# A change to a kernel

A Trainium2 kernel in raw Bass. Each change is traced through the code before it is run; then its result is given, and at the end why.

## The inputs

From the reference program:

~~~python
D_MODEL = 1024
BATCH = 1
SEQ = 512
DEPTH = 2
DEC_BATCH = 8
DEC_SEQ = 1
PAST_LEN = 512
PAGE_SIZE = 128
N_A_LAYERS = DEPTH // 2
N_B_LAYERS = DEPTH - N_A_LAYERS
SSM_EXPAND = 2
SSM_WIDTH = SSM_EXPAND * D_MODEL
SSM_GROUP = 16
SSM_GROUPS = SSM_WIDTH // SSM_GROUP
SSM_STATE = 64
SSM_CHUNK = 128
DT_MIN = 0.001
DT_MAX = 0.1
HEAD_DIM = 64
N_HEADS = D_MODEL // HEAD_DIM
ATTN_WIDTH = N_HEADS * HEAD_DIM
DILATION_GROUPS = ((128, 1), (512, 4), (2048, 16))
N_GROUPS = len(DILATION_GROUPS)
MAX_WINDOW = max(w for w, _ in DILATION_GROUPS)
ALIBI_MAX_EXP = 8.0
RMS_EPS = 1e-6
NEG_INF = -1e30
kernel_name = 'yoco_s5_dilated_alibi_step'
~~~

The reference program's inputs, by name, type and shape:

~~~text
x_prompt: float32 [1, 512, 1024]
x_sample: float32 [8, 1, 1024]
state_s5_re: float32 [1, 8, 128, 64]
state_s5_im: float32 [1, 8, 128, 64]
cache_kv: float32 [8, 512, 2, 16, 64]
a_norm_pre: float32 [1, 1024]
a_w_in: float32 [1, 1024, 4096]
a_lam_re: float32 [1, 128, 64]
a_lam_im: float32 [1, 128, 64]
a_log_dt: float32 [1, 128]
a_b_re: float32 [1, 128, 64, 16]
a_b_im: float32 [1, 128, 64, 16]
a_c_re: float32 [1, 128, 16, 64]
a_c_im: float32 [1, 128, 16, 64]
a_d: float32 [1, 2048]
a_w_glu: float32 [1, 2048, 4096]
a_b_glu: float32 [1, 4096]
a_w_out: float32 [1, 2048, 1024]
a_norm_post: float32 [1, 1024]
kv_norm: float32 [1024]
w_kv: float32 [1024, 2048]
b_norm_pre: float32 [1, 1024]
b_w_in: float32 [1, 1024, 4096]
b_w_out: float32 [1, 1024, 1024]
b_norm_post: float32 [1, 1024]
~~~

## The kernel

This version passes the check below. Parts that the changes do not touch are left out, as marked.

~~~python
import math
from contextlib import ExitStack
import concourse.bass as bass
from concourse import mybir
F32 = mybir.dt.float32
F32R = mybir.dt.float32r
ALU = mybir.AluOpType
ACT = mybir.ActivationFunctionType
AX_X = mybir.AxisListType.X
P = 128
D = 1024
DT = D // P
W2 = 2048
WT = W2 // P
SEQ = 512
NS = 8
# ... lines 17 to 47 left out
class Dense:
    def __init__(self, nc, mem, name, units, first):
        def sem(x):
            return nc.alloc_semaphore(f"{name}_{x}")
        self.nc = nc
        self.mem = mem
# ... lines 54 to 58 left out
        self.unit_read = sem("unit_read")
# ... lines 60 to 63 left out
    def split_hi(self, act, n, s, turn):
        act.wait_ge(self.landed[s], 16 * (turn + 1))
        act.wait_ge(self.unit_read, n + 1)
# ... lines 67 to 71 left out
    def start(self, pe):
        pe.sem_inc(self.unit_read, 2)
        for a in range(2):
            pe.sem_inc(self.acc_free[a], 1)
    def load_first(self, sp, before=None, total=0):
# ... lines 77 to 83 left out
    def split_hi_first(self, act, before=None, total=0):
        for n in range(2):
            act.wait_ge(self.landed[n], 16)
            if before:
                act.wait_ge(before.unit_read, total + n + 1)
            act.activation(self.mem.wh[n][:, :, :], self.mem.raw[n][:, :, :], ACT.Copy).then_inc(self.hi_ready, 1)
    def split_hi_next(self, act, n, before, total):
        act.wait_ge(self.landed[n], 16)
        act.wait_ge(before.unit_read, total + n + 1)
# ... lines 93 to 97 left out
    def wait_tile(self, eng, t):
        eng.wait_ge(self.unit_read, (t + 1) * self.units + 2)
# ... lines 100 to 102 left out
    def products(self, a, s, xh, xl, k0, first, last, wait_block=None):
        nc, mem = self.nc, self.mem
# ... lines 105 to 113 left out
        ins.then_inc(self.unit_read, 1)
    def first_tiles(self, pe, xh, xl, wait_block):
        nc, mem = self.nc, self.mem
# ... lines 117 to 119 left out
        for k in range(8):
            wait_block(k)
            for a in range(2):
# ... lines 123 to 126 left out
                if k == 7:
                    ins.then_inc(self.unit_read, 1)
# ... lines 129 to 157 left out
    mem = Memory(nc)
    o = 0
    mem.ident, o = mem.at("ident", [P, P], o)
    mem.ones, o = mem.at("ones", [P, P], o)
    mem.vec, o = mem.at("vec", [P, NVEC], o)
    mem.cst, o = mem.at("cst", [P, 8], o)
    o = 2048
    mem.xT, o = mem.at("xT", [P, DT, TOK], o)
    mem.acth_at = o
    mem.acth, o = mem.at("act_hi", [P, WT, TOK], o, F32R)
    mem.actl_at = o
    mem.actl, o = mem.at("act_lo", [P, WT, TOK], o, F32R)
    mem.ring_at = o
    mem.raw, mem.wh, mem.wl = [], [], []
# ... lines 172 to 179 left out
    mem.rest = o
    return mem
class Norm:
    def __init__(self, nc, mem, name, at):
        def sem(x):
            return nc.alloc_semaphore(f"{name}_{x}")
        self.nc, self.mem, self.name = nc, mem, name
# ... lines 187 to 222 left out
        mem = self.mem
# ... lines 224 to 237 left out
        mem = self.mem
# ... lines 239 to 265 left out
def intake(nc, mem, ten, dram):
    R = mem.rest
    mem.XH, o = mem.at("XH", [P, 2, NP, YC], R)
    xh_end = o
    mem.Ct, o = mem.at("Ct", [P, 2, NP, CH], o)
    mem.apow, o = mem.at("apow", [P, L + 1, 2, NP], o)
    mem.kts, o = mem.at("kernel_rows", [P, WT, 2 * P - CH], o)
    mem.p3_at = mem.scan_at = o
    mem.Bt, o = mem.at("Bt", [P, 2, NP, CH], o)
    mem.cb, o = mem.at("cb", [P, L, 2, NP], o)
    U = []
    mem.ux_at = o
# ... lines 278 to 286 left out
    mem.a8, o = mem.at("a8_matrix", [P, 2, 2, NP], o)
# ... lines 288 to 308 left out
    mem.Xs, a = mem.at("Xs", [P, 2, NP, NS], 2048)
    mem.C_early, a = mem.at("c_tab_early", [P, BP, 2, P], a)
    mem.so, a = mem.at("state_out", [P, 2, NS, NP], a)
    mem.srow = [mem.at(f"state_rows{z}", [NP, NS + 1, P], (8192, 2048)[z])[0] for z in range(2)]
# ... lines 313 to 330 left out
    dn = Dense(nc, mem, "u_proj", 1, [w[:, :, cols(n)] for n in range(2)])
    mem.z_proj = nxt = Dense(nc, mem, "z_proj", 1, [w[:, :, W2 + P * n:W2 + P * n + P] for n in range(2)])
    with ExitStack() as ctx:
        def sem(x):
            return nc.alloc_semaphore(f"intake_{x}")
# ... lines 336 to 346 left out
        mem.chunks_stored = chunks_stored = [sem("chunks_stored0"), sem("chunks_stored1")]
# ... lines 348 to 421 left out
        def _(act):
# ... lines 423 to 490 left out
            for i in range(2):
# ... lines 492 to 494 left out
                act.wait_ge(dn.unit_read, WT + i + 1)
# ... lines 496 to 805 left out
def gate_and_scan(nc, mem, ten, dram):
# ... lines 807 to 817 left out
    mem.terms, a = mem.at("couple_terms", [P, 2, 2, BP, NC // 2], a)
    mem.total, a = mem.at("couple_sum", [P, 2, BP, NC // 2], a)
    mem.final_at = a
    terms, total = mem.terms, mem.total
    a, mem.U_early = mem.actl_at + DT * TOK * 4, []
# ... lines 823 to 827 left out
    with ExitStack() as ctx:
        def sem(x):
            return nc.alloc_semaphore(f"scan_{x}")
        dn = mem.z_proj
# ... lines 832 to 906 left out
def outputs(nc, mem, ten, dram):
# ... lines 908 to 925 left out
    mem.glu = nxt = Dense(nc, mem, "glu", 2, [w_glu[:, 8 * n:8 * n + 8, W2:W2 + P] for n in range(2)])
# ... lines 927 to 931 left out
    with ExitStack() as ctx:
        def sem(x):
            return nc.alloc_semaphore(f"outputs_{x}")
        t_full, t_moved = sem("toeplitz_full"), sem("toeplitz_moved")
# ... lines 936 to 943 left out
        mem.states_stored = s_out
# ... lines 945 to 963 left out
        def _(pe):
            def toeplitz(m):
# ... lines 966 to 970 left out
                ins.then_inc(t_full, 1)
            def products(m):
                b, s = m // 2, m % 2
                if b >= 2:
                    pe.wait_ge(U_in[b % 2], 16 * (b // 2))
                if b >= 1:
                    pe.wait_ge(tab, b)
                pe.wait_ge(t_moved, m + 1)
                if m >= 2:
                    pe.wait_ge(y_moved, 2 * m - 2)
                for c in range(4):
                    for e in range(2):
                        g = 8 * s + 2 * c + e
                        nc.tensor.matmul(aux[2 * s + e][0:YC, P * c:P * c + P], U[b][:, g, :], T[b % 2][:, :, CH * g:CH * g + CH],
                                         start=c == 0, stop=False, skip_group_check=True)
                for c in range(4):
                    for z in range(2):
                        for e in range(2):
                            q = slice(64 * e, 64 * e + 64)
                            ins = nc.tensor.matmul(aux[2 * s + e][0:YC, P * c:P * c + P], mem.XH[q, z, 4 * m + c, :],
                                                   C8[b][q, 4 * s + c, z, :], start=False, stop=z == 1, skip_group_check=True)
                            if c == 3 and z == 1:
                                ins.then_inc(y_full, 1)
            def state_rows(r):
                pe.wait_ge(ended, r // 3 + 1)
                for i, at in enumerate((0, P, 1024 - P)):
                    z, n = divmod(3 * r + i, NS + 1)
                    nc.tensor.transpose(acc[1][0:NP, at:at + P],
                                        so[:, z, n - 1, :] if n else mem.XH[:, z, :, NC], mem.ident[:, :])
            def rows(m):
                pe.wait_ge(y_moved, 2 * m + 2)
                if m:
                    pe.wait_ge(gel, m)
                if m > 10:
                    pe.wait_ge(s_free, m - 10)
                if m >= 10:
                    state_rows(m - 10)
                nc.tensor.transpose(acc[1][:, 255 + SEQ:256 + TOK], Yt[m % 2][NC:C_LAST, 0, :], mem.ident[NC:C_LAST, NC:C_LAST])
                for j in range(L):
                    ins = nc.tensor.transpose(acc[1][:, 256 + NC * j:256 + NC * j + NC], Yt[m % 2][0:NC, j, :],
                                              mem.ident[0:NC, 0:NC])
                ins.then_inc(r_full, 1)
            toeplitz(0)
            for m in range(WT):
                if m + 1 < WT:
                    toeplitz(m + 1)
                products(m)
                if m:
                    rows(m - 1)
            rows(WT - 1)
            nxt.start(pe)
            nxt.early_tile(pe, mem.acth, mem.actl, lambda k: pe.wait_ge(lo_r, k + 3))
        @block.scalar
        def _(act):
            def copy_t(m):
                act.wait_ge(t_full, m + 1)
                if m >= 4:
                    act.wait_ge(y_full, 2 * m - 6)
                act.activation(T[m // 2 % 2][:, :, P * (m % 2):P * (m % 2) + P],
                               acc[0][:, :].rearrange("p (j k) -> p j k", j=L), ACT.Copy).then_inc(t_moved, 1)
            def copy_y(m):
                if m >= 2:
                    act.wait_ge(r_full, m - 1)
                for h in range(2):
                    act.wait_ge(y_full, 2 * m + h + 1)
                    act.activation(Yt[m % 2][:, :, :].rearrange("n j (c e o) -> n e j c o", e=2, o=CH)[:, h, :, :, :],
                                   aux[2 * (m % 2) + h][0:YC, :].rearrange("n (c j o) -> n j c o", c=4, j=L),
                                   ACT.Copy).then_inc(y_moved, 1)
            def gelu(m):
                act.wait_ge(r_full, m + 1)
                act.wait_ge(lo_r, m + 1)
                act.activation(yt[m % 2][:, :], columns(acc[1]), ACT.Gelu_apprx_tanh).then_inc(gel, 1)
                act.wait_ge(gel, m + 1)
                act.activation(mem.acth[:, m, :], yt[m % 2][:, :], ACT.Copy).then_inc(hi_r, 1)
            def copy_state_rows(r):
                act.wait_ge(r_full, r + 11)
                rows, at = srow[r // 3], 3 * (r % 3)
                act.activation(rows[:, at:at + 2, :],
                               acc[1][0:NP, 0:2 * P].rearrange("p (s m) -> p s m", m=P), ACT.Copy)
                act.activation(rows[:, at + 2, :], acc[1][0:NP, 1024 - P:1024], ACT.Copy).then_inc(s_free, 1)
            copy_t(0)
            for m in range(WT):
# ... lines 1053 to 1058 stand in the diff
                    copy_state_rows(m - 11)
            nxt.split_hi_first(act)
            gelu(WT - 1)
            copy_state_rows(WT - 11)
            nxt.split_hi(act, 2, 0, 1)
        @block.vector
        def _(v):
            v.sem_inc(lo_r, 2)
            v.sem_inc(mul, 1)
            def build(b):
                if b >= 3:
                    v.wait_ge(y_full, 4 * b - 4)
                c_table(mem, v, b, t1, t2, C8[b], mul, b - 1)
                v.sem_inc(tab, 1)
                if b == 1:
                    couple(mem, v, mem.a8, NB - 1, 0, 1, mem.terms, mem.total, chain, 0)
            count = [0]
            def link(ins):
                count[0] += 1
                ins.then_inc(fin, 1)
                v.wait_ge(fin, count[0])
            def final(z):
                hr, hi = (mem.XH[:, y, :, C_FIRST:C_LAST].rearrange("p c s -> p s c") for y in range(2))
                x, y, op = ((hr, hi, ALU.subtract), (hi, hr, ALU.add))[z]
                ar = mem.apow[:, 1, 0, :].unsqueeze(1).broadcast_to([P, NS, NP])
                ai = mem.apow[:, 1, 1, :].unsqueeze(1).broadcast_to([P, NS, NP])
                v.tensor_tensor(so[:, z, :, :], x, ar, ALU.mult)
                link(v.tensor_tensor(s2[:, :, :], y, ai, ALU.mult))
                link(v.tensor_tensor(so[:, z, :, :], so[:, z, :, :], s2[:, :, :], op))
                link(v.tensor_tensor(so[:, z, :, :], so[:, z, :, :], mem.Xs[:, z, :, :].rearrange("p c s -> p s c"), ALU.add))
                v.sem_inc(ended, 1)
            def low(m):
                v.wait_ge(hi_r, m + 1)
                v.tensor_tensor(mem.actl[:, m, :], yt[m % 2][:, :], mem.acth[:, m, :].bitcast(F32),
                                ALU.subtract).then_inc(lo_r, 1)
            build(1)
            for b in range(1, NB):
                low(2 * b - 2)
                if b + 1 < NB:
                    build(b + 1)
                if b in (5, 6):
                    final(b - 5)
                low(2 * b - 1)
            for m in range(WT - 2, WT):
                low(m)
def glu(nc, mem, ten, dram):
    o = mem.rest
    mem.yh, o = mem.at("y_hi", [P, WT, TOK], o, F32R)
    mem.yl, o = mem.at("y_lo", [P, WT, TOK], o, F32R)
    mem.glu_end = o
    sg, zt, yt = [], [], []
    for s in range(2):
        for name, l in (("sig", sg), ("z_in", zt), ("y_f32", yt)):
            t, o = mem.at(f"{name}{s}", [P, TOK], o)
            l.append(t)
    w = blocks(ten["a_w_glu"][0, :, :])
    with ExitStack() as ctx:
        def sem(x):
            return nc.alloc_semaphore(f"gate_{x}")
        dn = mem.glu
        w_out = blocks(ten["a_w_out"][0, :, :])
        mem.a_out = nxt = Dense(nc, mem, "a_out", 2, [w_out[:, 8 * n:8 * n + 8, 0:P] for n in range(2)])
        z_in = [sem("z_in0"), sem("z_in1")]
        gated, prod = sem("gated"), sem("product")
        hi_r, lo_r = sem("hi_ready"), sem("lo_ready")
        block = ctx.enter_context(nc.Block())
        @block.sync
        def _(sp):
            def tile(i, s, h, have=0):
                for a in range(have, 2):
                    for u in range(2):
                        at = bass.ds((i + WT) * P - a * W2, P)
                        dn.load(sp, 4 * i + 2 * a + u, u, w[:, 8 * u:8 * u + 8, at])
                sp.wait_ge(prod, i + 1)
                sp.dma_start(zt[s][:, :], dram["z"][cols(i), :]).then_inc(z_in[s], 16)
            sp.sem_inc(prod, 2)
            tile(0, 0, 0, 2)
            paired(sp, 1, WT, tile)
            nxt.load_first(sp, dn, 4 * WT)
            nxt.load_second(sp, [w_out[:, 8 * n:8 * n + 8, P:2 * P] for n in range(2)])
# ... lines 1139 to 1194 left out
def residual(nc, mem, name, dn, ten_w, units, xh, xl, gains, o_at, norm_at, natural=False, next_norm=None,
# ... lines 1196 to 1203 left out
    with ExitStack() as ctx:
        def sem(x):
            return nc.alloc_semaphore(f"{name}_{x}")
# ... lines 1207 to 1316 left out
    mem.kv_norm = Norm(nc, mem, "norm_kv", mem.glu_end + 6 * TOK * 4)
    wk = blocks(ten["w_kv"])
    mem.proj = Dense(nc, mem, "proj", 1, [wk[:, :, cols(n)] for n in range(2)])
    residual(nc, mem, "a_out", mem.a_out, ten["a_w_out"][0, :, :], 2, mem.yh, mem.yl, V_APOST, mem.acth_at, mem.glu_end,
             next_norm=mem.kv_norm, nxt=mem.proj, tokens=(ten["x_prompt"][0, :, :], ten["x_sample"][:, 0, :]))
BQ = 3 * DT
# ... lines 1323 to 1332 left out
def mixer(nc, mem, ten, dram):
# ... lines 1334 to 1339 left out
    vT, qT, S, PT = [], [], [], []
# ... lines 1341 to 1365 left out
    linv, o = mem.at("prob_scale", [P, 8], o)
    scT, o = mem.at("d_scoresT", [P, 3, NS, N_HEADS], o)
    rows, o = mem.at("sample_rows", [P, P], o)
    od, o = mem.at("d_out", [P, DT, NS], o)
    y_s, o = mem.at("gated_sample", [P, DT, NS], o)
    drow, o = mem.at("distance_row", [P, P + 1], o)
    scol, o = mem.at("slope_column", [P, 3], o)
    pick, o = mem.at("sequence_of_row", [P, NS], o)
    st, o = mem.at("d_stats", [P, 4], o)
    prod_at = o
    prod, o = mem.at("d_products", [P, 3, HALF, P], o)
    qrow, _ = mem.at("q_rows", [3 * NS, P], 1408)
    qb = [mem.at(f"q_spread{n}", [P, HALF, 3, P], at)[0]
          for n, at in enumerate((mem.actl_at, mem.actl_at + 3 * TOK * 4, q_at))]
    at, a = mem.at("k_rows0", [P, HALF, 2, P], mem.actl_at + 3 * TOK * 4 + 3 * HALF * P * 4)
    assert a <= mem.actl_at + DT * TOK * 4
    krow = [at, mem.at("k_rows1", [P, HALF, 2, P], vt_at)[0]]
    V = []
    half = 4096
    for n, at in enumerate([x + half * i for i in range(4) for x in (mem.rest, k_end, k_end + 4 * half)] +
                           [s_at, s_at + half, q_at, q_at + half]):
        V.append(mem.at(f"v_rows{n}", [P, D], at)[0])
    a = q_at + 2 * half
    qkz, a = mem.at("qk_new", [P, 3, P], a)
    sc, a = mem.at("d_scores", [P, KEYS], a)
    PTd, a = mem.at("d_probsT", [P, 2, P + 16], a)
    assert a <= s_at
    vnew, a = mem.at("v_new", [NS, D], pt_at)
    diag, a = mem.at("p_new_diagonal", [P, P], a)
    pnew, a = mem.at("p_new", [NS, P + 16], a)
    joined = [mem.at("d_joined0", [P, D], a)[0], mem.at("d_joined1", [P, D], vt_at)[0]]
    assert a + half <= pt_at + 2 * 4 * 3 * P * 4
    raw_at = [near_at, mem.ring_at, mem.ring_at + half, mem.ring_at + 4 * half]
    high_at = [prod_at, mem.ring_at + 2 * half, mem.ring_at + 3 * half, mem.ring_at + 5 * half]
    for at in (mem.acth_at, mem.actl_at):
        for i in range(2):
            raw_at.append(at + DT * TOK * 4 + 2 * half * i)
            high_at.append(at + DT * TOK * 4 + 2 * half * i + half)
    mem.wh.append(mem.at("w_hi2", [P, 8, P], s_at, F32R)[0])
    mem.wl.append(mem.at("w_lo2", [P, 8, P], s_at + half, F32R)[0])
    wo = [mem.at(f"w_out{k}", [P, D], raw_at[k])[0] for k in range(DT)]
    wol = [mem.at(f"w_out_lo{k}", [P, D], raw_at[k], F32R)[0] for k in range(DT)]
    woh = [mem.at(f"w_out_hi{k}", [P, D], high_at[k], F32R)[0] for k in range(DT)]
    xr, a = mem.at("x_rows", [P, 5, D], mem.rest)
    prow = []
    for s in range(2):
        t, a = mem.at(f"y_part{s}", [P, D], a)
        prow.append(t)
    grow, a = mem.at("gain_rows", [P, D], a)
    ysq, a = mem.at("y_squares", [P, D], a)
    ysum, a = mem.at("y_sums", [P, 8], a)
    yroot, a = mem.at("y_roots", [P, 8], a)
    yrstd, a = mem.at("y_rstd", [P, 8], a)
    assert a <= r_end
    ot, _ = mem.at("attn_out", [P, DT, TOK], mem.acth_at)
    kR, _ = mem.at("k_residue", [P, DT, TOK], mem.acth_at)
    zb, _ = mem.at("zb", [P, DT, TOK], mem.actl_at)
    mem.ylo, _ = mem.at("o_lo", [P, DT, TOK], mem.acth_at, F32R)
    mem.yhi, _ = mem.at("o_hi", [P, DT, TOK], mem.actl_at, F32R)
    acc, aux = mem.acc, mem.aux
    bank = [acc[1][:, 0:512], acc[1][:, 512:1024]]
    const = ten["constants"]
    cache = ten["cache_kv"].rearrange("s t z h d -> s t z (h d)")
    wk, wb = blocks(ten["w_kv"]), blocks(ten["b_w_in"][0, :, :])
    token = [0, P, 2 * P, 3 * P, TOK - P]
    order = [0, 1, 2, 4, 3]
    home = [acc[0], acc[1], mem.pair[1], acc[0], acc[1]]
    def weights(t):
        if t < 2 * DT:
            return wk[:, :, cols(t)]
        if t < 2 * DT + BQ:
            f, g = divmod(t - 2 * DT, 3)
            return wb[:, :, cols(DT * g + f)]
        return wb[:, :, cols(BQ + t - 2 * DT - BQ)]
    Q0, Z0 = 2 * DT, 2 * DT + BQ
    def slot_of(t, i):
        return SLOTS * (t - Q0) + i
    def turned_at(t):
        if t < 2:
            return ()
# ... lines 1446 to 1451 stand in the diff
        for u in range(8):
            unit_at[9 * (f + 1) + u] = 8 * f + u
    slot_for = {n: s for s, n in unit_at.items()}
    last_slot = slot_for[UNITS - 1] + LAG + 2
    def acc_of(t):
        f = t - Z0
        if f < 4:
            return 0, DT + 1 + t - Q0
        return (f + 1) % 2, (DT + 1 + BQ + 4 if f % 2 else DT + 1) + (f - 4) // 2
    def unit(n):
        f, r, h = n // 8, n // 2 % 4, n % 2
        return f, h, r, slice(HD * h, HD * h + HD)
    with ExitStack() as ctx:
        def sem(x):
            return nc.alloc_semaphore(f"mix_{x}")
        dn, nm = mem.proj, mem.kv_norm
        kv_ready, t_full, t_moved = sem("kv_ready"), sem("rows_transposed"), sem("rows_moved")
        kv_out, tab_in, kr_ready = sem("kv_stored"), sem("tables_in"), sem("k_residue_ready")
        q_ready, z_raw, z_ready = sem("q_ready"), sem("z_raw"), sem("z_ready")
        s_full, biased, minned = sem("scores"), sem("biased"), sem("row_min")
        exped, scaled, summed = sem("exped"), sem("scaled"), sem("prob_sum")
        p_full, p_moved = sem("probs_transposed"), sem("probs_moved")
        o_full, o_moved = sem("out_full"), sem("out_moved")
        gated, y_hi, y_lo = sem("gated"), sem("y_hi"), sem("y_lo")
        smp_full, smp_moved, new_kv = sem("sample_rows"), sem("sample_rows_moved"), sem("new_kv_stored")
        d_in, qb_in = [sem("d_rows_in0"), sem("d_rows_in1")], [sem("q_spread0"), sem("q_spread1")]
        qr_full, qr_moved, qr_out = sem("q_rows_full"), sem("q_rows_moved"), sem("q_rows_stored")
        multiplied, scored, zeroed, qk = sem("d_multiplied"), sem("d_scored"), sem("q_sample_zeroed"), sem("qk_new")
        c_in, v_in, vn_in = sem("d_constants_in"), [sem(f"v_in{s}") for s in range(NS)], sem("v_new_in")
        d_full, d_min, d_exp, d_norm = sem("d_scores"), sem("d_max"), sem("d_exped"), sem("d_normed")
        dp_full, dp_moved, dp_new = sem("d_probs"), sem("d_probs_moved"), sem("d_new_moved")
        dv_full, dv_moved, do_full = sem("d_values"), sem("d_values_moved"), sem("d_out_full")
        ys_ready, ys_hi, ys_lo = sem("y_sample"), sem("y_sample_hi"), sem("y_sample_lo")
        dve = sem("dve_chain")
        wo_in = [sem(f"w_out_in{k}") for k in range(DT)]
        wo_hi, wo_lo, wo_lo_v = sem("w_out_hi"), sem("w_out_lo_pool"), sem("w_out_lo_dve")
        xr_full, xr_moved, g_in = sem("x_rows_full"), sem("x_rows_moved"), sem("gain_rows_in")
        r_full, r_squared, r_rooted, r_read = sem("y_rows_full"), sem("y_squared"), sem("y_rooted"), sem("y_rows_read")
        r_scaled, r_ready, r_stored = sem("y_scaled"), sem("y_ready"), sem("y_stored")
        block = ctx.enter_context(nc.Block())
        @block.sync
        def _(sp):
            def store_k():
                sp.wait_ge(t_moved, DT)
                out = ten["p_kv"][0, :, 0, :, :].rearrange("(b t) h d -> b t (h d)", b=4)
                for b in range(4):
                    sp.dma_start(out[b], knat[:, b, :]).then_inc(kv_out, 16)
            def store_v():
                sp.wait_ge(t_moved, 3 * DT)
                out = ten["p_kv"][0, :, 1, :, :].rearrange("(b t) (f e) d -> b t f (e d)", b=4, f=DT)
                for b in range(4):
                    sp.dma_start(out[b], vnat[:, :, b, :]).then_inc(kv_out, 16)
            def tables():
                sp.wait_ge(nm.act_lo, 2 * DT)
                sp.dma_start(near[:, :, :], const[:, 0:1024].rearrange("p (r k) -> p r k", r=4)).then_inc(tab_in, 16)
                sp.dma_start(far[:, :, :], const[:, 1024:1280].rearrange("p (g k) -> p g k", g=2)).then_inc(tab_in, 16)
                sp.dma_start(slope[:, :], const[:, 1280:1328]).then_inc(tab_in, 16)
            def store_new_kv(f):
                sp.wait_ge(smp_moved, 1)
                out = ten["s_kv"][:, SEQ - 1, :, :, :].rearrange("s z h d -> z s (h d)")
                for z in range(2):
                    at = NS * (DT * z + f)
                    sp.dma_start(out[z, :, cols(f)], rows[at:at + NS, :]).then_inc(new_kv, 16)
            def decode_rows(m):
                f, s, i = m // 2, HALF * (m % 2), m % 2
                if m < 2:
                    sp.wait_ge(dn.unit_read, 2 * DT + 2)
                else:
                    sp.wait_ge(scored, 3 * m - 3)
                for z, at in enumerate((slice(SEQ - P, SEQ), slice(0, SEQ - 3, 4))):
                    sp.dma_start(krow[i][:, :, z, :],
                                 cache[s:s + 4, at, 0, cols(f)].rearrange("s t x -> t s x")).then_inc(d_in[i], 16)
            def store_q(f):
                sp.wait_ge(qr_moved, f + 1)
                sp.dma_start(dram["q"][f, :, :], qrow[:, :]).then_inc(qr_out, 16)
            def spread_q(f):
                sp.wait_ge(qr_out, 16 * f + 16)
                for h in range(2):
                    if f:
                        sp.wait_ge(scored, 6 * f - 3 + 3 * h)
                    to = qb[spread_at(2 * f + h)]
                    sp.dma_start(to[:, :, :, :], dram["q"][f:f + 1, 3 * HALF * h:3 * HALF * h + 3 * HALF, :]
                                 .rearrange("o (s g) d -> o s g d", g=3).broadcast_to([P, HALF, 3, P])
                                 ).then_inc(qb_in[h], 16)
            def v_rows(n):
                s, z = divmod(n, 2)
                at = slice(0, SEQ - 3, 4) if z else slice(SEQ - P, SEQ)
                sp.dma_start(V[n][:, :], cache[s, at, 1, :]).then_inc(v_in[s], 16)
            def small_tables():
                sp.dma_start(drow[:, 0:P], const[:, 1328:1328 + P]).then_inc(c_in, 16)
                sp.dma_start(scol[:, :], const[:, 1328 + P:1331 + P]).then_inc(c_in, 16)
                sp.dma_start(pick[:, :], const[:, 1331 + P:1331 + P + NS]).then_inc(c_in, 16)
            v_at = {Q0 + 14 + 6 * f: f for f in range(3)}
            rows_at = {Q0 + 6 + 3 * f: f for f in range(DT)}
            for t in range(2, TILES):
                dn.load(sp, t, t % 2, weights(t))
                if t == 12:
                    store_k()
# ... lines 1550 to 1557 stand in the diff
                    store_new_kv(t - Q0 - 8)
                if t in rows_at:
                    store_q(rows_at[t])
                    if rows_at[t]:
                        decode_rows(2 * rows_at[t])
                if t - 1 in rows_at:
                    f = rows_at[t - 1]
                    if f == DT - 1:
                        sp.wait_ge(s_full, 8 * (DT - 1))
                    spread_q(f)
                    if f:
                        decode_rows(2 * f + 1)
                if t in v_at:
                    f = v_at[t]
                    sp.wait_ge(kv_out, 16 * 8)
                    sp.wait_ge(o_full, 2 * f + 2)
                    for n in range(3 * f, 3 * f + 3):
                        v_rows(n)
            sp.wait_ge(o_full, DT)
            sp.wait_ge(new_kv, 16 * 2 * DT)
            sp.dma_start(vnew[:, :], ten["s_kv"][:, SEQ - 1, 1, :, :].rearrange("s h d -> s (h d)")).then_inc(vn_in, 16)
            for n in range(9, 12):
                v_rows(n)
            def load_out(k):
                sp.dma_start(wo[k][:, :], ten["b_w_out"][0, P * k:P * k + P, :]).then_inc(wo_in[k], 16)
            def store_rows(n):
                i, at = order.index(n), token[n]
                yp = ten["y_prompt"][0, :, :].rearrange("(c j) d -> j c d", j=L)
                for h in range(2):
                    sp.wait_ge(r_ready, 2 * i + h + 1)
                    half = slice(512 * h, 512 * h + 512)
                    if n < 4:
                        for j in range(2):
                            sp.dma_start(yp[2 * n + j, :, half], xr[64 * j:64 * j + 64, n, half]).then_inc(r_stored, 16)
                    else:
                        sp.dma_start(ten["y_sample"][:, 0, half], xr[P - NS:P, n, half]).then_inc(r_stored, 16)
            sp.wait_ge(biased, UNITS)
            load_out(0)
            sp.wait_ge(scored, 6 * DT)
            for n in range(12, 2 * NS):
                v_rows(n)
            for k in range(1, 3):
                sp.wait_ge(dn.lo_ready, TILES + k)
                load_out(k)
            sp.wait_ge(dn.unit_read, TILES + 2)
            for k in range(3, DT):
                load_out(k)
            sp.wait_ge(dv_full, 4)
            sp.dma_start(grow[:, :], ten["b_norm_post"][0:1, :].broadcast_to([P, D])).then_inc(g_in, 16)
            for n in order:
                store_rows(n)
            sp.wait_ge(r_stored, 16 * 18)
            sp.wait_ge(mem.cache_moved, 16 * NS)
        @block.gpsimd
        def _(pool):
            def finish_unit(n):
                pool.wait_ge(summed, n + 1)
                i = n % 8
                x = S[n % 4]
                pool.tensor_tensor(x[:, 2, :], x[:, 2, :], x[:, 3, :], ALU.add).then_inc(scaled, 1)
                pool.wait_ge(scaled, 2 * n + 1)
                pool.tensor_scalar(x[:, 0:3, :], x[:, 0:3, :], linv[:, i:i + 1], None, ALU.mult).then_inc(scaled, 1)
            pool.memset(qs[:, :, :, :, :], 0.0).then_inc(zeroed, 1)
            for t in range(TILES):
                if t >= Q0:
                    for i in range(SLOTS):
                        n = unit_at.get(slot_of(t, i) - 1)
                        if n is not None:
                            finish_unit(n)
                if t == 0:
                    pool.wait_ge(dn.hi_ready, 3)
                    pool.tensor_tensor(mem.wl[2][:, :, :], mem.raw[0][:, :, :], mem.wh[2][:, :, :].bitcast(F32),
                                       ALU.subtract).then_inc(dn.lo_ready, 1)
                elif t + 2 < TILES:
                    dn.split_lo(pool, t + 2, t % 2)
            for k in range(4):
                pool.wait_ge(wo_hi, k + 1)
                pool.tensor_tensor(wol[k][:, :], wo[k][:, :], woh[k][:, :].bitcast(F32), ALU.subtract).then_inc(wo_lo, 1)
        @block.tensor
        def _(pe):
            xk = (mem.acth[:, 0:DT, :], mem.actl[:, 0:DT, :])
            xb = (mem.acth[:, DT:, :], mem.actl[:, DT:, :])
            def turn_rows(m):
                f = m % DT
                pe.wait_ge(kv_ready, m + 1)
                if m < DT:
# ... lines 1644 to 1647 left out
                    ins.then_inc(t_full, 1)
                else:
# ... lines 1650 to 1653 left out
                    ins.then_inc(t_full, 1)
                    for r in range(4):
                        ins = nc.tensor.transpose(aux[2][:, cols(r)], residue(vT[f % 2][:, :], r), mem.ident[:, :])
                    ins.then_inc(t_full, 1)
# ... lines 1658 to 1761 left out
            for t in range(Q0, TILES):
                a, turn = acc_of(t)
                pe.wait_ge(dn.acc_free[a], turn)
                if t == Z0 + 4:
                    pe.wait_ge(biased, UNITS)
                pe.wait_ge(dn.lo_ready, t + 3)
                for k in range(8):
# ... lines 1769 to 1773 left out
                    if k == 7:
                        ins.then_inc(dn.unit_read, 1)
# ... lines 1776 to 1788 left out
                if t == Q0:
                    turn_rows(2 * DT - 1)
                    turn_new_kv()
                if t == Z0 + 3:
# ... lines 1793 to 1802 left out
                if t == Z0 + 5:
                    turn_probs_new()
                if t == Z0 + 6:
# ... lines 1806 to 1849 left out
        def _(v):
# ... lines 1851 to 1855 left out
            def kv_tile(m):
                f = m % DT
                dn.wait_tile(v, m)
                if m >= DT + 2:
                    v.wait_ge(t_full, DT + 2 * (f - 1))
# ... lines 1861 to 1960 left out
            for t in range(Q0, TILES):
# ... lines 1962 to 1979 left out
                if t == Z0 + 2:
                    v.wait_ge(q_ready, BQ)
                    new_scores()
                if t == Z0 + 4:
                    v.memset(PTd[:, :, P:P + 16], 0.0)
                    v.memset(pnew[:, P:P + 16], 0.0)
                if t == Z0 + 4:
# ... lines 1987 to 2027 left out
        def _(act):
            def move_rows(m):
                f = m % DT
                if m < DT:
                    act.wait_ge(t_full, m + 1)
                    act.activation(knat[:, :, cols(f)], aux[0][:, :].rearrange("p (b x) -> p b x", b=4),
                                   ACT.Copy).then_inc(t_moved, 1)
                else:
                    for i, dst in enumerate((vnat, vres)):
                        act.wait_ge(t_full, DT + 2 * f + i + 1)
# ... lines 2038 to 2043 left out
                act.wait_ge(qr_full, f + 1)
                if f:
                    act.wait_ge(qr_out, 16 * f)
                act.activation(qrow[:, :], aux[3][0:3 * NS, 0:P], ACT.Copy).then_inc(qr_moved, 1)
            def move_values(part):
                act.wait_ge(dv_full, 2 * part + 2)
                act.activation(joined[part][:, 512:1024], aux[3 - 2 * part][:, :], ACT.Copy).then_inc(dv_moved, 1)
            def q_tile(t):
                f, g = divmod(t - Q0, 3)
                dn.wait_tile(act, t)
                if t == Q0:
                    act.wait_ge(kv_out, 16 * 4)
                if f >= 2:
                    act.wait_ge(s_full, 8 * (f - 1))
                x = columns(acc[0])
                if t == Q0:
                    act.wait_ge(zeroed, 1)
                for e in range(2):
                    half = slice(HD * e, HD * e + HD)
                    act.activation(qs[half, f, :, g, e], x[half, SEQ:TOK], ACT.Copy, scale=HD ** -0.5)
                act.activation(by_residue(qT[f % 2][:, g, :]),
                               x[:, 0:SEQ].rearrange("p (j r c) -> p j r c", j=2, r=4), ACT.Copy,
                               scale=HD ** -0.5).then_inc(q_ready, 1)
                act.wait_ge(q_ready, t - Q0 + 1)
                act.sem_inc(dn.acc_free[0], 1)
            def z_tile(t):
                f = t - Z0
                dn.wait_tile(act, t)
                x, (a, turn) = columns(acc[acc_of(t)[0]]), acc_of(t)
                func, done = (ACT.Copy, z_raw) if f < 5 else (ACT.Silu, z_ready)
                act.wait_ge(scored, 6 * DT - 6 if f < 3 else 6 * DT)
                act.activation(zb[:, f, :], x, func).then_inc(done, 1)
                act.wait_ge(done, f + 1)
                act.sem_inc(dn.acc_free[a], 1)
            def exps(n):
                i = n % 8
                x = S[n % 4][:, :, :].rearrange("p a k -> p (a k)")
                act.wait_ge(minned, n + 1)
                act.activation(x, x, ACT.Exp, scale=-1.0, bias=nmin[:, i:i + 1],
                               accum_out=lsum[:, i:i + 1]).then_inc(exped, 1)
            def move_probs(n):
                f, h, r, half = unit(n)
                act.wait_ge(p_full, n + 1)
                if n >= 8:
                    act.wait_ge(o_full, f)
                act.activation(PT[h][:, r, :, :], aux[n % 2][:, 0:3 * P].rearrange("p (c x) -> p c x", c=3),
                               ACT.Copy).then_inc(p_moved, 1)
            def high(f):
                act.wait_ge(gated, f + 1)
                act.activation(mem.yhi[:, f, 0:SEQ], ot[:, f, 0:SEQ], ACT.Copy).then_inc(y_hi, 1)
            def out_high(k):
                act.wait_ge(wo_in[k], 16)
                if k < 3:
                    act.wait_ge(scored if k == 0 else dn.unit_read, 6 * DT if k == 0 else TILES + 1)
                act.activation(woh[k][:, :], wo[k][:, :], ACT.Copy).then_inc(wo_hi, 1)
            def move_x(n):
                act.wait_ge(xr_full, n + 1)
                act.activation(xr[:, n, :], mem.pair[n % 2][:, :], ACT.Copy).then_inc(xr_moved, 1)
            nm.apply_hi(act, 0)
            act.wait_ge(dn.landed[0], 32)
            act.activation(mem.wh[2][:, :, :], mem.raw[0][:, :, :], ACT.Copy).then_inc(dn.hi_ready, 1)
            for t in range(2 * DT):
                if t:
                    dn.split_hi(act, t + 2, t % 2, t // 2 + 1)
                if t < DT:
                    nm.apply_tile_hi(act, DT, t, DT)
                for m in turned_at(t):
                    move_rows(m)
            for t in range(Q0, TILES):
                for i in range(SLOTS):
                    slot = slot_of(t, i)
                    if i == 2:
                        q_tile(t) if t < Z0 else z_tile(t)
                    n = unit_at.get(slot - 1)
                    if n is not None:
                        exps(n)
                    n = unit_at.get(slot - LAG)
                    if n is not None:
                        move_probs(n)
                    if slot % 9 == 1 and 1 < slot <= 9 * DT + 1:
# ... lines 2124 to 2131 stand in the diff
                    move_rows(2 * DT - 1)
                    move_new_kv()
                if t == Z0 + 4:
                    act.wait_ge(d_min, 1)
                    act.activation(sc[:, :], sc[:, :], ACT.Exp, bias=st[:, 1:2], accum_out=st[:, 2:3]).then_inc(d_exp, 1)
                    for f in range(5):
                        act.activation(zb[:, f, :], zb[:, f, :], ACT.Silu).then_inc(z_ready, 1)
                for f in {Z0 + 5: (0, 1, 2), Z0 + 6: (3, 4), Z0 + 7: (5, 6)}.get(t, ()):
                    high(f)
                if t == Z0 + 6:
                    for k in range(3):
                        out_high(k)
                if t == Z0 + 7:
                    move_values(0)
            high(DT - 1)
            move_values(1)
            out_high(3)
            act.wait_ge(ys_ready, 1)
            act.activation(mem.yhi[:, :, SEQ:TOK], y_s[:, :, :], ACT.Copy).then_inc(ys_hi, 1)
            for k in range(4, DT):
                out_high(k)
                move_x(k - 4)
            move_x(4)
            for i in range(5):
                act.wait_ge(r_full, i + 1)
                act.activation(ysq[:, :], home[i][:, :], ACT.Square, accum_out=ysum[:, i:i + 1]).then_inc(r_squared, 1)
                act.wait_ge(r_squared, i + 1)
                act.activation(yroot[:, i:i + 1], ysum[:, i:i + 1], ACT.Sqrt, scale=1.0 / D,
                               bias=mem.cst[:, 0:1]).then_inc(r_rooted, 1)
INS = ["x_prompt", "x_sample", "state_s5_re", "state_s5_im", "cache_kv", "a_norm_pre", "a_w_in", "a_lam_re",
       "a_lam_im", "a_log_dt", "a_b_re", "a_b_im", "a_c_re", "a_c_im", "a_d", "a_w_glu", "a_b_glu", "a_w_out",
       "a_norm_post", "kv_norm", "w_kv", "b_norm_pre", "b_w_in", "b_w_out", "b_norm_post"]
OUTS = [("y_prompt", (1, SEQ, D)), ("y_sample", (NS, 1, D)), ("p_re", (1, 1, G, ST)), ("p_im", (1, 1, G, ST)),
        ("p_kv", (1, SEQ, 2, N_HEADS, HD)), ("s_re", (1, NS, G, ST)), ("s_im", (1, NS, G, ST)),
        ("s_kv", (NS, SEQ, 2, N_HEADS, HD))]
def trunk(nc, ten, phases=99):
    mem = plan(nc)
    dram = {
        "u": nc.dram_tensor("scratch_u", (W2, TOK), F32, kind="Internal").ap(),
        "z": nc.dram_tensor("scratch_z", (W2, TOK), F32, kind="Internal").ap(),
        "q": nc.dram_tensor("scratch_q", (DT, 3 * NS, P), F32, kind="Internal").ap(),
        "u_chunks": nc.dram_tensor("scratch_u_chunks", (NB, P, BG, YC), F32, kind="Internal").ap(),
    }
    with ExitStack() as ctx:
        mem.acc = [ctx.enter_context(nc.psum_tensor(f"acc{a}", [P, 1024], F32)) for a in range(2)]
        mem.pair = [ctx.enter_context(nc.psum_tensor(f"aux{a}", [P, 1024], F32)) for a in range(2)]
        mem.aux = [mem.pair[a // 2][:, 512 * (a % 2):512 * (a % 2) + 512] for a in range(4)]
        mem.cache_moved = nc.alloc_semaphore("cache_moved")
        parts = (intake, gate_and_scan, outputs, glu, ssm_out, mixer)[:phases]
        for group in (parts[:2], parts[2:]):
            with nc.cleanup_on_exit():
                for f in group:
                    f(nc, mem, ten, dram)
    return mem
def constants(np):
    far = np.float32(-1e30)
    n = np.arange(P)
    at = 4 * (n % 32)[:, None, None] + np.arange(4)[None, :, None]
    own = np.arange(2 * P)[None, None, :] - at - P * (n >= 32)[:, None, None]
    near = np.where((own <= 0) & (own >= -P), own, far)
    own = n[None, :] - n[:, None]
    tabs = [near.reshape(P, 4 * 2 * P), np.where(own <= 0, 4 * own, far),
            np.where((own <= 0) & (own % 4 == 0), 4 * own, far)]
    slopes = -np.broadcast_to(np.array(SLOPE, np.float64).reshape(1, 3 * N_HEADS), (P, 3 * N_HEADS))
    row = np.broadcast_to((n[None, :] - P), (P, P))
    steps = np.array([1.0, 4.0, 4.0]).reshape(3, 1)
    d_slopes = np.tile((np.array(SLOPE, np.float64) * steps).T, (NS, 1))
    pick = (n[:, None] // N_HEADS == np.arange(NS)[None, :]).astype(np.float32)
    return np.concatenate(tabs + [slopes, row, d_slopes, pick], axis=1).astype(np.float32)
def kernel(**inputs):
    import numpy as np
    import concourse.bacc as bacc
    from concourse.bass_utils import run_bass_kernel_spmd
    nc = bacc.Bacc("TRN2", target_bir_lowering=False, num_devices=1)
    arrays, ten = {}, {}
    for name in INS:
        a = np.ascontiguousarray(inputs[name])
        arrays[name] = a
        ten[name] = nc.dram_tensor(name, a.shape, mybir.dt.from_np(a.dtype), kind="ExternalInput").ap()
    arrays["constants"] = constants(np)
    ten["constants"] = nc.dram_tensor("constants", arrays["constants"].shape, F32, kind="ExternalInput").ap()
    for name, shape in OUTS:
        ten[name] = nc.dram_tensor(name, shape, F32, kind="ExternalOutput").ap()
# ... lines 2215 to 2217 left out
~~~

## The check

Each version is built for the chip and then run in the instruction-level simulator with its race detector on. The run must end, and the outputs must be finite and agree with the reference within bounds. A version can fail by a data race, a semaphore race, a deadlock, NaN or inf, wrong values, a read of memory that it has not written, or a refusal by the build. The simulator fills memory that was never written with NaN and refuses most reads of bytes that still belong to an earlier tile. The race detector takes semaphore waits and drains, with what follows from them, as order. Queue order serves between TensorE's matmuls and transposes, except in the row-tile case below; on another engine it does not order a compute instruction's write after an earlier compute instruction's read, whatever the distance. It also counts as data races, when nothing orders them, two engines on one PSUM bank and 32-partition quadrant, reads included; two matmuls from different row tiles of one tiling mode into one bank and quadrant; and two Pool instructions in which different Q7 cores both read or both write the same 16 partitions, the cores being counted from each operand's start partition. A wait on an engine's compute instruction covers its earlier compute instructions. Most reads of SBUF or PSUM bytes last written under another tensor's name are refused, padding included.

## Change 1, to the kernel above

~~~diff
--- before.py
+++ after.py
@@ -1053,6 +1053,9 @@
                 if m + 1 < WT:
                     copy_t(m + 1)
                 copy_y(m)
+                if m % 3 == 0 and m // 3 < NS // 2:
+                    act.dma_start(ten["s_kv"][m // 3, 0:SEQ - 1, :, :, :],
+                                  ten["cache_kv"][m // 3, 1:SEQ, :, :, :]).then_inc(mem.cache_moved, 16)
                 if m:
                     gelu(m - 1)
                 if m >= 11:
@@ -1446,6 +1449,7 @@
         return (t - 2,) if t <= DT else (t - 2, t - 1) if t == DT + 1 else (t - 1,)
     def spread_at(m):
         return 2 if m == 2 * DT - 1 else (m + 1) % 2
+    copy_at = {Q0 + 8 + 5 * i: NS // 2 + i for i in range(NS // 2)}
     score_at = {9 * f + (14 if f else 16) + i: (2 * f + i // 3, i % 3) for f in range(DT) for i in range(6)}
     unit_at = {}
     for f in range(DT):
@@ -1550,8 +1554,9 @@
                 if t == 13:
                     tables()
                     small_tables()
+                if t == Q0 + 7:
+                    store_v()
                 if t == Q0 + 4:
-                    store_v()
                     decode_rows(0)
                     decode_rows(1)
                 if Q0 + 8 <= t < Q0 + 8 + DT:
@@ -2124,8 +2129,8 @@
                         move_q(slot // 9 - 1)
                 if t + 2 < TILES:
                     dn.split_hi(act, t + 2, t % 2, t // 2 + 1)
-                if t < Z0 and (t - Q0) % 3 == 2:
-                    s = (t - Q0) // 3
+                if t in copy_at:
+                    s = copy_at[t]
                     act.dma_start(ten["s_kv"][s, 0:SEQ - 1, :, :, :],
                                   ten["cache_kv"][s, 1:SEQ, :, :, :]).then_inc(mem.cache_moved, 16)
                 if t == Q0:
~~~

### Trace

1. The diff, hunk by hunk.
 - `outputs`, scalar: four DRAM-to-DRAM copies `cache_kv` → `s_kv`, at m = 0, 3, 6, 9, each adding 16 to `mem.cache_moved`.
 - `mixer`: new `copy_at`, tiles Q0+8+5i to sequences 4+i.
 - `mixer`, sync: `store_v()` goes from t == Q0+4 to t == Q0+7; `decode_rows(0)` and `decode_rows(1)` stay at Q0+4.
 - `mixer`, scalar: the copy condition becomes `t in copy_at`.

2. Copy coverage. `m // 3 < NS // 2` with NS = 8 admits m = 0, 3, 6, 9, giving s = 0..3. With DT = 8, Q0 = 16, BQ = 24 and Z0 = 40, `copy_at` is {24:4, 29:5, 34:6, 39:7}, all inside the scalar loop from Q0. That is eight copies and 8·16 = 128, which equals the last wait `sp.wait_ge(mem.cache_moved, 16 * NS)`. Only the full total is waited for, so mixed completions cannot satisfy it early.

3. Do the copies touch anything else? They write rows 0..510 of `s_kv`; `store_new_kv` writes row 511 and `vnew` reads row 511. The source is an input. The Trainium skill's DMA page says SP and ACT may both issue plain DMAs. `outputs` and `mixer` sit in the same group `parts[2:]`, and the semaphore is allocated outside both. Nothing fails here.

4. Does the later `store_v` starve anyone? It waits `t_moved` ≥ 3*DT = 24, completed by `move_rows(15)` on scalar at t == Q0. `q_tile(16)` wants only `kv_out` ≥ 64, given by `store_k` at t = 12. The wait `kv_out` ≥ 128 comes on sync at t = 30 (`v_at`), after the new place at 23. No cycle appears in the printed lines.

5. What did the old position order? Before, sync ran `store_v()` first at t = 20, with `sp.wait_ge(t_moved, 3 * DT)`, and only then both decode loads. Now those loads precede that wait. `decode_rows(1)` has f = 0, i = 1 and writes `krow[1]`, made by `mem.at("k_rows1", [P, HALF, 2, P], vt_at)`: 4·2·128·4 = 4096 bytes from `vt_at`. The name and the companion `vT` list point to the transposed V buffers; their allocation is in left-out lines 1341 to 1365. `vT[f % 2]` is read by `turn_rows`, whose residue transposes take 512 prompt columns, so a buffer holds at least 2048 bytes, and two adjacent buffers of TOK columns (520·4 = 2080) would put bytes 2080..4095 of `k_rows1` in `vT[1]`.

6. Which wait still guards that write? For m < 2, `sp.wait_ge(dn.unit_read, 2 * DT + 2)` is 18. By `wait_tile`, tile t is complete at t+3, so 18 means tiles 0..15. But `turn_rows(2 * DT - 1)` stands on tensor under `if t == Q0`, after tile 16's increment to 19. Value 18 therefore covers neither the reads of `vT[1]` by `turn_rows(15)` nor the vector's `kv_tile(15)`, which itself begins by waiting for tile 15 (18) before it fills `vT[1]`.

7. Could `dn.load(sp, 20, 0, ...)`, just in front, supply the order? Its waits are left out. Reuse of `raw[0]` requires tile 18 to have been split. Scalar runs `split_hi(act, 18, 0, 9)`, waiting `unit_read` ≥ 19, and only afterwards, still at t == Q0, `move_rows(15)`. Pool's `split_lo` of 18 is at its t = 16. So that reuse chain proves tile 16 complete, which is 19. `turn_rows(15)` follows tile 16 on tensor; only 20 (tile 17) would cover it. Reuse of the raw slot does not demand 20.

8. Do other sync waits before t = 20 help? `store_k` waits `t_moved` ≥ 8 and `tables` waits `nm.act_lo`; neither reaches V feature 7. `decode_rows(0)` has the same 18, and its target `krow[0]` is in the `actl` region: the transfer reads xb's neighbourhood only below DT*TOK*4, the half used by `xk`, finished with tile 15. That one stays covered; `krow[1]` does not.

9. Would hardware timing conceal it? The HBM load is issued after tile 16, while the five-part transposes of V row 7 may be about as far along. The detector judges order by semaphores, and none connects the DMA write to those reads or to the vector write. The Trainium skill's overview states that engines are independent and meet only through semaphores.

10. Weighing. Copies, counts and the late V store hold. The lost `t_moved` ≥ 24 before `decode_rows(1)` leaves the DMA into the `vt_at` bytes unordered with the last V tile's write and transposes. Overwritten values would be secondary; the forecast is a data race in SBUF. The remaining doubt is the left-out placement of `vT`.

Verdict before the run: it fails with a data race (chance of passing: 10 in 100).

### Result

The version failed with a data race.

~~~text
RaceCondition: Single-core race (core 0)
WRITE(k_rows1_6507) without proper synchronization with prior op READ(vT1_6475) which is PE instruction #7648, but this WRITE is only synchronized with PE instructions through #7647. The current op is SDMA packets on HWDGE queue of SP (qSPDynamicHW) engines 0,1,2,3,4,5,6,7,8,9,10,11,12,13,14,15 (#320 on engine 0).
Prior Instruction I-8220 :  PE Matmult wait:S[mix_rows_moved]>=22 out=[dt.float32@aux0_set+512:[[1024, 128], [1, 128]]] in=[dt.float32@ident_49_set:[[128, 128], [1, 128]], dt.float32@vT1_6475_set:[[512, 128], [1, 128]]] start_tensor_calc=True stop_tensor_calc=True is_transpose=True tile_size=(128, 128) tile_position=(0, 0) 
Current Instruction I-6628 :  SP DMACopy wait:S[proj_unit_read]>=18 out=[dt.float32@k_rows1_6507_set:[[1024, 128], [256, 4], [1, 128]]] in=[dt.float32@cache_kv_set+4980736:[[2048, 128], [1048576, 4], [1, 128]]] queue=qSPDynamicHW mode=Copy oob_is_err=True cce_op=AluOpType.bypass single_packet=False ant_dge_precooked=True  update:S[mix_d_rows_in1]+=16
~~~

## Trying a fix

Steps 5 to 7 found this: `decode_rows(1)` writes `k_rows1_6507` after only `S[proj_unit_read]>=18`, while PE #7648 still reads `vT1_6475`. Moving `store_v()` removed the order. A repair supplies `t_moved` at `3 * DT` before the decode loads, and the store stays late.

~~~diff
--- before.py
+++ after.py
@@ -1558,4 +1558,5 @@
                     store_v()
                 if t == Q0 + 4:
+                    sp.wait_ge(t_moved, 3 * DT)
                     decode_rows(0)
                     decode_rows(1)
~~~

The value 24 comes after `move_rows(15)` has waited for both transpose sets of the last V tile, so the `vT[1]` reads and their earlier write precede the load. The passing version held the same wait at this tile, so no new cycle is expected. Before `decode_rows(0)` it restores the old order for both loads. The remaining risk is a fault hidden behind this one, from the late `store_v()` or the copies begun in `outputs`; the printed counts show none. Chance of passing: 90 in 100.

The patched version passed the check.

The pass confirms that the wait for 24 closes the race and that `store_v()` can stay at Q0+7, with the copies moved; the patched version was not run on a chip. The patch cures the fault but adds more order than needed: `decode_rows(0)`, which step 8 finds covered, waits too. A wait between the two calls would be narrower, though no run tested it. The try's reading of 24 rests partly on left-out lines 2038 to 2043, where the V moves raise `t_moved`; the printed wait for `3 * DT` in `store_v()` and the message's `S[mix_rows_moved]>=22` fit two increments for each V tile.

## Why change 1 failed

The deciding rule is that bytes reused across engines need a semaphore path from the old reader to the new writer. It comes from the message and from the Trainium skill, whose overview calls unsynchronised concurrent access across engines a real hazard. Before the change, the wait inside `store_v()` stood ahead of both decode loads and supplied that path. A chip could load cache rows over V data before PE reads them. Whether they collide depends on timing.

The trace in hindsight. The forecast was right. Steps 5 and 6 decided it, with step 7 closing the indirect route; the message's "through #7647" agrees with them.

Step 5's "two adjacent buffers of TOK columns (520·4 = 2080)" is false: the message shows a `vT1` pitch of 512, so 2048 bytes each. That step rested on left-out lines; the message settles the pitch, and the race report the overlap with `k_rows1`.

Step 8's "the transfer reads xb's neighbourhood" is false: it writes `krow[0]`, inside the `xk` half.

Step 9's "five-part transposes" is false: there are two groups, each ending in a `t_full` increment, the second alone with four transposes.

Step 7 used left-out waits in `dn.load`.

To carry over. When an instruction and its wait are moved on a queue, check which later instructions relied on that wait, and compare the order they have left, direct or through other waits, with the last accesses to the bytes they overwrite.
